# A change to a kernel

A Trainium2 kernel in Tile. Each change is traced through the code before it is run; then its result is given, and at the end why.

## The inputs

From the reference program:

~~~python
D_MODEL = 1024
BATCH = 1
SEQ = 256
DEPTH = 2
HEAD_DIM = 64
EPS = 1e-6
MLA_HEADS = 8
MLA_NOPE = 64
MLA_ROPE = 32
MLA_V = 64
Q_LORA = 384
KV_LORA = 256
ROPE_THETA = 10000.0
Q_BLOCK = 128
DIL_HEADS = 8
DIL_PATTERNS = ((128, 1), (512, 4), (2048, 16))
DIL_BLOCK = max(w // d for (w, d) in DIL_PATTERNS)
MOBA_HEADS = 16
MOBA_BLOCK = 256
MOBA_TOPK = 3
MOBA_QCHUNK = 16
D_FF = 4 * D_MODEL
PLE_DIM = 256
N_EVEN = (DEPTH + 1) // 2
N_ODD = DEPTH // 2
EVEN_IN = Q_LORA + KV_LORA + MLA_ROPE + 3 * DIL_HEADS * HEAD_DIM
EVEN_MIX = MLA_HEADS * MLA_V + DIL_HEADS * HEAD_DIM
ODD_MIX = MOBA_HEADS * HEAD_DIM
GRID_W = 64
CTX_LEN = 256
CONV_W = 1024
CONV_K = 3
N_HEADS = 8
N_KV_HEADS = 2
HEAD_DIM_2 = 128
GROUP = N_HEADS // N_KV_HEADS
ROPE_AXIS_DIM = HEAD_DIM_2 // 2
ROPE_PAIRS = ROPE_AXIS_DIM // 2
ATTN_SCALE = HEAD_DIM_2 ** -0.5
GLA_HEADS = 4
GLA_DK = D_MODEL // 2
GLA_DV = D_MODEL
GLA_DKH = GLA_DK // GLA_HEADS
GLA_DVH = GLA_DV // GLA_HEADS
GLA_RANK = 16
def setup_inputs(seed=0):
    out = dict(first_inputs(seed))
    for name, value in second_inputs(seed + 1).items():
        if name != "x":
            out[name + "_2"] = value
    return out
def setup_inputs(seed=0):
    import zlib
    import numpy as np
    out = dict(_drawn_inputs(seed))
    spreads = {}
    factors = {'e_cq_norm': 8.0,
     'e_ckv_norm': 5.026,
     'e_qn_nope': 8.0,
     'e_qn_rope': 8.0,
     'e_kn_nope': 8.0,
     'e_kn_rope': 8.0,
     'e_dil_qn': 5.114,
     'e_dil_kn': 5.759,
     'o_qn': 7.651,
     'o_kn': 5.922,
     'ple_norm': 6.004,
     'g_pre_2': 3.747,
     'g_post_2': 7.265,
     'q_norm_g_2': 200.0,
     'k_norm_g_2': 200.0,
     'b_decay_fwd_2': 64.0,
     'b_decay_bwd_2': 64.0,
     'gla_norm_g_2': 200.0,
     'b_gate_2': 8.0}
    for name, (base, spread) in spreads.items():
        noise = np.random.default_rng([zlib.crc32(name.encode()), seed]).standard_normal(out[name].shape)
        drawn = base * np.exp(spread * noise) if base else spread * noise
        out[name] = jnp.asarray(drawn.astype(out[name].dtype))
    for name, factor in factors.items():
        out[name] = (out[name] * factor).astype(out[name].dtype)
    return out
~~~

## The kernel

This version passes the check below. Parts that the changes do not touch are left out, as marked.

~~~python
import math
from contextlib import ExitStack
from itertools import chain
import numpy as np
import concourse.bass as bass
import concourse.tile as tile
from concourse import mybir
from concourse._compat import with_exitstack
F32 = mybir.dt.float32
F32R = mybir.dt.float32r
I32 = mybir.dt.int32
AF = mybir.ActivationFunctionType
OP = mybir.AluOpType
X = mybir.AxisListType.X
PSUM = bass.MemoryType.PSUM
BIG = 1e30
EPS = 1e-6
P = 128
D = 1024
MM512 = 0.22
MLA_SCALE = 96.0 ** -0.5
TWO_PI = 2.0 * math.pi
def _bits(v, grid):
    return math.floor(v / grid + 0.5) * grid
def _pi_parts():
    parts, rest = [], TWO_PI
    for g in (2.0 ** -4, 2.0 ** -11, 2.0 ** -18, 2.0 ** -25):
        q = _bits(rest, g)
        parts.append(q)
        rest -= q
    parts.append(rest)
    return parts
def _wrap_parts(e):
    from decimal import Decimal, getcontext
    getcontext().prec = 60
    pi2 = 2 * Decimal("3.14159265358979323846264338327950288419716939937510582097494")
    v = Decimal(2) ** e
    r = v - (v / pi2).to_integral_value() * pi2
    r = float(r)
    hi = _bits(r, 2.0 ** -6)
    return hi, r - hi
MASKS = 7
TAIL_FROM = 1
# ... lines 44 to 50 stand in the diff
def make_consts():
    c = {}
    s = np.arange(P)[:, None]
    t = np.arange(P)[None, :]
    f = np.float32
    u = np.zeros((P, 5, P), f)
    u[:, 0] = np.eye(P, dtype=f)
    u[:, 1] = (s <= t) / 16.0
    u[:, 2] = (s >= t) / 16.0
    u[:, 3] = (s > t) / 16.0
    u[:, 4] = (s < t) / 16.0
    c["c_mats"] = u.reshape(P, 5 * P)
    lm = np.zeros((P, MASKS, P), np.int32)
    for l in range(MASKS):
        b = P >> l
        lm[:, l] = ((s // b) == (t // b)) & ((s // (b // 2)) != (t // (b // 2)))
    c["c_lmask"] = lm.reshape(P, MASKS * P)
    q = np.arange(P)[:, None] + P
    k = np.arange(2 * P)[None, :]
    dist = q - k
    c["c_mcausal"] = np.where(dist >= 0, 0.0, -BIG).astype(f)
    cnt = (dist <= 128).astype(int) + (dist % 4 == 0).astype(int) + (dist % 16 == 0).astype(int)
    cnt = np.where(dist >= 0, cnt, 0)
    with np.errstate(divide="ignore"):
        c["c_mdil"] = np.where(cnt > 0, 8.0 * np.log(np.maximum(cnt, 1)), -BIG).astype(f)
    kp = np.arange(256, dtype=np.float64)[None, :]
    sl8 = 2.0 ** (-8.0 * np.arange(1, 9) / 8)[:, None]
    sl16 = 2.0 ** (-8.0 * np.arange(1, 17) / 16)[:, None]
    c["c_alibi"] = np.concatenate([sl8.astype(f) * kp * 8, sl16.astype(f) * kp * 8], 0).astype(f).reshape(1, 24 * 256)
    n = np.arange(256)
    fr = (10000.0 ** (-np.arange(32, dtype=f) * f(2.0) / f(64))).astype(f)
    ar = ((n // 64).astype(f)[:, None] * fr).astype(f)
    ac = ((n % 64).astype(f)[:, None] * fr).astype(f)
# ... lines 84 to 112 left out
def layout(inp):
# ... lines 114 to 123 left out
    o["rows"] = np.concatenate([a[n].reshape(-1) for n, _ in ROWS]).reshape(1, NROW)
# ... lines 125 to 149 left out
class Kern:
# ... lines 151 to 157 left out
        self.ps = pool("ps", 1, space=PSUM)
# ... lines 159 to 163 left out
    def sb(self, tag, shape, bufs=1, dt=F32):
        self.nuid += 1
        return self.big.tile(shape, dt, name=f"{tag}_{self.nuid}", tag=tag, bufs=bufs)
# ... lines 167 to 174 left out
        return self.ps.tile([P, 512], F32, name=f"mm_{self.nuid}", tag="mm", bufs=4)
    def tpbank(self):
        self.nuid += 1
        return self.ps.tile([P, 512], F32, name=f"tp_{self.nuid}", tag="sh", bufs=4)
    def atbank(self):
        self.nuid += 1
        return self.ps.tile([P, 512], F32, name=f"at_{self.nuid}", tag="sh", bufs=4)
# ... lines 182 to 184 left out
    def load_consts(self):
        nc, i, cp = self.nc, self.i, self.cp
        g = lambda n, shape, dt=F32: cp.tile(shape, dt, name=n)
# ... lines 188 to 194 left out
        self.pos = g("pos", [P, 2], I32)
# ... lines 196 to 207 left out
    def unit(self, w, r0, kc, c0, n, tr=False):
# ... lines 209 to 217 left out
        for k0 in range(0, kc, per):
            kk = min(per, kc - k0)
            for n0 in range(0, n, wide):
                hi, lo = (self.wp.tile([P, 1024], F32R, name=f"w{a}{u}_{k0}_{n0}", tag=f"w{a}", bufs=4)[:, :kk * wide]
# ... lines 222 to 228 left out
    def tr_mm(self, ps, hi, lo, x):
        for j, (h, l) in enumerate(zip(hi, lo)):
            nk, m = h.shape[1:]
            for k in range(nk):
                self.mm3(ps[:m, j], h[:, k], l[:, k], x.hi[:, k], x.lo[:, k], k == 0, k == nk - 1)
    def mm3(self, ps, sh, sl, mh, ml, first, last):
        mm = self.nc.tensor.matmul
        mm(ps, sl, mh, start=first, stop=False)
        mm(ps, sh, ml, start=False, stop=False)
        mm(ps, sh, mh, start=False, stop=last)
    def gemm_nat(self, x, w, blocks, cb, nk=8, r0=0, final=False):
        for b, (c0, n) in enumerate(blocks):
            banks = [self.mmbank() for _ in range(2)]
            kc = min(nk, 2 * (1024 // n))
            for k0 in range(0, nk, kc):
                kk = min(kc, nk - k0)
                hi, lo = self.unit(w, r0 + k0 * P, kk, c0, n)
                per = 1024 // n
                end = k0 + kk == nk
                order = [(k1, t) for k1 in range(0, kk, per) for t in range(2)]
                if final and end and b == len(blocks) - 1:
                    order.sort(key=lambda o: o[1])
                for j, (k1, t) in enumerate(order):
                    for k in range(k1, min(kk, k1 + per)):
                        a = (slice(None), k0 + k, slice(t * P, (t + 1) * P))
                        self.mm3(banks[t][:, :n], x.hi[a], x.lo[a], hi[k], lo[k],
                                 k0 + k == 0, k0 + k == nk - 1)
                    if end and all(q != t for _, q in order[j + 1:]):
                        cb(b, t, banks[t][:, :n], c0, n)
                yield (kk * 6 * MM512 * n / 512, 0)
    def gemm_tr(self, x, w, c0, cb, nk=8, width=256):
        hi, lo = self.unit(w, 0, nk, c0, width, tr=True)
        bank = self.mmbank()
        ps = bank.rearrange("p (a b) -> p a b", a=2)
# ... lines 263 to 275 stand in the diff
            nc.vector.tensor_mul(z, y, y)
            nc.vector.scalar_tensor_tensor(z, z, -0.5, a, op0=OP.mult, op1=OP.mult)
            nc.vector.scalar_tensor_tensor(y, z, 1.5, y, op0=OP.add, op1=OP.mult)
        return y
    def xpair(self, s):
# ... lines 281 to 286 stand in the diff
            ps = self.tpbank().rearrange("p (a b) -> p a b", a=2)
            for c in range(n):
                for t in range(2):
                    self.nc.tensor.transpose(ps[:, c, t * P:(t + 1) * P],
# ... lines 291 to 297 stand in the diff
            T = self.sb
            xb = T(tag + "B", [P, 2, D])
            ntag = "mr"
        else:
            tag = f"n{s}"
            ntag = "ntmp"
            xb = T("tm", [P, 2, D])
        p = self.xpair(s)
        if ms is None:
            ms = T(tag + "ms", [P, 2, 2], bufs=2)
            for t in range(2):
                for b in range(2):
# ... lines 310 to 316 stand in the diff
        for k in range(8):
            ps = banks[k // 2][:, k % 2]
            if isinstance(gain, tuple):
                A, B = gain
                tmp = T(ntag, [P, 256], bufs=2)
                nc.vector.tensor_scalar(tmp, ps, A[:, k:k + 1], B[:, k:k + 1], op0=OP.mult, op1=OP.add)
                nc.scalar.activation(p.hi[:, k], ps, AF.Identity, bias=B[:, k:k + 1], scale=A[:, k:k + 1])
                nc.vector.tensor_sub(p.lo[:, k], tmp, p.hi[:, k].bitcast(F32))
            else:
                nc.scalar.mul(p.hi[:, k], ps, gain[:, k:k + 1])
                nc.vector.scalar_tensor_tensor(p.lo[:, k], ps, gain[:, k:k + 1],
                                               p.hi[:, k].bitcast(F32), op0=OP.mult, op1=OP.subtract)
        return p
    def split_psum(self, p, c0, n, ps):
        nc = self.nc
        nc.scalar.copy(p.hi[:, c0:c0 + n], ps[:, :n])
        nc.vector.tensor_sub(p.lo[:, c0:c0 + n], ps[:, :n], p.hi[:, c0:c0 + n].bitcast(F32))
    def split_sb(self, p, c0, n, src, scale=None):
        nc = self.nc
        if scale is not None:
            nc.scalar.mul(p.hi[:, c0:c0 + n], src, scale)
            nc.vector.scalar_tensor_tensor(p.lo[:, c0:c0 + n], src, scale, p.hi[:, c0:c0 + n].bitcast(F32),
                                           op0=OP.mult, op1=OP.subtract)
            return
        nc.scalar.copy(p.hi[:, c0:c0 + n], src)
        nc.vector.tensor_sub(p.lo[:, c0:c0 + n], src, p.hi[:, c0:c0 + n].bitcast(F32))
    def rope1(self):
        nc, v = self.nc, self.nc.vector
        t = self.cp.tile([P, 10, 32], F32, name="ropew")
        T = lambda k: t[:, k]
        V3 = lambda k: t[:, k].rearrange("p (a b) -> p a b", a=2)
        pf = self.cp.tile([P, 2], F32, name="posf")
# ... lines 349 to 352 left out
        ts, stt, tt = v.tensor_scalar, v.scalar_tensor_tensor, v.tensor_tensor
        def rnd(dst, src, s):
            ts(dst, src, s, M, op0=OP.mult, op1=OP.add)
# ... lines 356 to 360 left out
        stt(b, m, -2.0 ** 16, ang, op0=OP.mult, op1=OP.add)
        rnd(m1, m, 2.0 ** -8)
        stt(m0, m1, -2.0 ** 8, m, op0=OP.mult, op1=OP.add)
        stt(s, m0, c0h, b, op0=OP.mult, op1=OP.add)
        stt(s, m1, c1h, s, op0=OP.mult, op1=OP.add)
        ts(low, m0, c0l, None, op0=OP.mult)
        stt(low, m1, c1l, low, op0=OP.mult, op1=OP.add)
        tt(k, s, low, op=OP.add)
        rnd(k, k, 1.0 / TWO_PI)
        pp = _pi_parts()
        for q in pp[:3]:
            stt(s, k, -q, s, op0=OP.mult, op1=OP.add)
        tt(s, s, low, op=OP.add)
        for q in pp[3:]:
            stt(s, k, -q, s, op0=OP.mult, op1=OP.add)
        lim = float(np.nextafter(np.float32(math.pi), np.float32(0)))
        ts(s, s, lim, -lim, op0=OP.min, op1=OP.max)
        nc.scalar.activation(b, s, AF.Abs)
        ts(b, b, -1.0, math.pi / 2, op0=OP.mult, op1=OP.add)
# ... lines 380 to 397 left out
    def head_rstd(self, src, tag, nh, hd, out, o0, dim, sq):
        nc = self.nc
        for t in range(2):
            nc.vector.tensor_reduce(out[:, t, o0:o0 + nh], sq[:, t], axis=X, op=OP.add)
# ... lines 402 to 419 left out
    def attn1(self, qT, kT, v, mask, scale, out, h0):
        nc = self.nc
        sm = self.sb("sm", [P, 2, 384], bufs=2)
        mx = self.sb("mx", [P, 4, 4], bufs=2)
# ... lines 424 to 426 left out
        for h in range(2):
# ... lines 428 to 431 left out
            for t in range(2):
                nk = P * (t + 1)
                j = h * 2 + t
                nc.vector.tensor_tensor_reduce(sl(h, t), bank[:, t * P:t * P + nk], mask[:, 256 - nk:], 1.0, -3e38,
                                               OP.add, OP.max, m[:, j:j + 1])
            nc.vector.tensor_scalar(nb[:, h * 2:h * 2 + 2], m[:, h * 2:h * 2 + 2], -scale, None, op0=OP.mult)
            for t in range(2):
                j = h * 2 + t
                nc.scalar.activation(sl(h, t), sl(h, t), AF.Exp, bias=nb[:, j:j + 1], scale=scale,
                                     accum_out=su[:, j:j + 1])
        nc.vector.reciprocal(ri, su)
        ob = self.atbank()[:, :256].rearrange("p (h t d) -> p h t d", h=2, t=2)
        for h in range(2):
            tp = self.tpbank()
            for b in range(3):
                nc.tensor.transpose(tp[:, b * P:(b + 1) * P], sm[:, h, b * P:(b + 1) * P], self.ident)
            pT = self.sb("pT", [P, 3, P], bufs=3)
            pv = tp[:, :384].rearrange("p (a b) -> p a b", a=3)
            if h % 2:
                nc.vector.tensor_copy(pT, pv)
            else:
                nc.scalar.copy(pT, pv)
            mm = nc.tensor.matmul
            mm(ob[:, h, 0], pT[:, 0], v(0, h), start=True, stop=True)
            mm(ob[:, h, 1], pT[:, 1], v(0, h), start=True, stop=False)
            mm(ob[:, h, 1], pT[:, 2], v(1, h), start=False, stop=True)
        rb = ri.rearrange("p (h t) -> p h t", h=2).unsqueeze(3).to_broadcast([P, 2, 2, 64])
        for t in range(2):
            nc.vector.tensor_tensor(out[:, t, h0:h0 + 2], ob[:, :, t], rb[:, :, t], op=OP.mult)
    def hsum(self):
        self.hms = self.sb("hms", [P, 2, 2], bufs=2)
    def add_h(self, h, last=True):
        def cb(b, t, ps, c0, n):
            self.nc.vector.tensor_add(h[:, t, c0:c0 + n], h[:, t, c0:c0 + n], ps)
            if last:
                self.square(h, self.hms, b, t, ps)
        return cb
# ... lines 469 to 475 stand in the diff
        def cb0(b, t, ps, c0, n):
            scr = self.sb("mscr", [P, 512])
            if b == 0:
                nc.scalar.activation(scr[:, :384], ps, AF.Square, accum_out=ms[:, 0, t:t + 1])
                nc.vector.tensor_copy(zq[:, t], ps)
            else:
                nc.scalar.activation(scr[:, :256], ps[:, :256], AF.Square, accum_out=ms[:, 1, t:t + 1])
                nc.scalar.activation(scr[:, 256:288], ps[:, 256:288], AF.Square, accum_out=ms[:, 2, t:t + 1])
                nc.vector.tensor_copy(zk[:, t], ps)
# ... lines 485 to 490 stand in the diff
        msb = self.sb("mmsb", [P, 2, 16])
        def cb1(b, t, ps, c0, n):
            if b < 2:
                scr = self.sb("mscr", [P, 512])
                nc.scalar.copy(zqk[:, b, t], ps)
                nc.scalar.activation(scr, ps, AF.Square)
                nc.vector.tensor_reduce(msb[:, t, b * 8:b * 8 + 8], scr.rearrange("p (h d) -> p h d", d=64), axis=X, op=OP.add)
            else:
                nc.vector.tensor_copy(zv[:, t], ps)
        dil = self.gemm_nat(xp, i["e_w_in"], [(672, 512), (1184, 512), (1696, 512)], cb1)
        yield (next(dil)[0], L1)
        self.rope1()
        rk = self.rstd(ms[:, 1], 2, 256, "mk")
        rr = self.rstd(ms[:, 2], 2, 32, "mr")
        rq = self.rstd(ms[:, 0], 2, 384, "mq")
        ck4 = self.sb("E2", [P, 2, 2, 256], dt=F32R)
        cq4 = self.sb("E3", [P, 2, 3, 256], dt=F32R)
        cq, ck = Pair(cq4[:, 0], cq4[:, 1]), Pair(ck4[:, 0], ck4[:, 1])
        for t in range(2):
            nc.vector.tensor_scalar(zk[:, t, :256], zk[:, t, :256], rk[:, t:t + 1], None, op0=OP.mult)
        for t in range(2):
            nc.vector.tensor_scalar(zk[:, t, 256:], zk[:, t, 256:], rr[:, t:t + 1], None, op0=OP.mult)
            nc.vector.tensor_scalar(zq[:, t], zq[:, t], rq[:, t:t + 1], None, op0=OP.mult)
        for z, nk, p, g in ((zk, 2, ck, "e_ckv_norm"), (zq, 3, cq, "e_cq_norm")):
            def evac(c0, n, ps):
                for c in range(n):
                    k = c0 + c
                    gc = self.col(g, k)
                    nc.scalar.mul(p.hi[:, k], ps[:, c], gc)
                    nc.vector.scalar_tensor_tensor(p.lo[:, k], ps[:, c], gc, p.hi[:, k].bitcast(F32),
                                                   op0=OP.mult, op1=OP.subtract)
            self.transposed([z[:, 0], z[:, 1]], nk, evac)
        lo, hi = slice(0, 16), slice(16, 32)
        tt = nc.vector.tensor_tensor
        krot = self.sb("mkrot", [P, 2, 2, 32])
        for t in range(2):
# ... lines 527 to 530 left out
            tt(krot[:, t, 0], krot[:, t, 0], krot[:, t, 1], op=OP.add)
        for pe, _ in dil:
# ... lines 533 to 535 left out
        msk = self.sb("mmsk", [P, 2, 8])
        def cbk(b, t, ps, c0, n):
            scr = self.sb("mscr", [P, 512])
            p4 = ps.rearrange("p (h d) -> p h d", d=128)
            nc.scalar.copy(kv[:, t, b * 4:b * 4 + 4], p4)
            nc.scalar.activation(scr[:, :256].rearrange("p (h d) -> p h d", d=64), p4[:, :, 0:64], AF.Square)
            nc.vector.tensor_reduce(msk[:, t, b * 4:b * 4 + 4], scr[:, :256].rearrange("p (h d) -> p h d", d=64), axis=X, op=OP.add)
        yield from self.gemm_nat(ck, i["e_w_ukv"], [(0, 512), (512, 512)], cbk, nk=2)
        q = self.sb("E2", [P, 2, 768])
        q4 = q.rearrange("p t (h d) -> p t h d", d=96)
        msq = self.sb("mmsq", [P, 2, 16])
        def cbq(b, t, ps, c0, n):
            scr = self.sb("mscr", [P, 512])
            nh = n // 96
            nc.scalar.copy(q[:, t, c0:c0 + n], ps)
            nc.scalar.activation(scr[:, :n], ps, AF.Square)
            s4 = scr[:, :n].rearrange("p (h d) -> p h d", d=96)
            nc.vector.tensor_reduce(msq[:, t, b * 4:b * 4 + nh], s4[:, :, 0:64], axis=X, op=OP.add)
            nc.vector.tensor_reduce(msq[:, t, 8 + b * 4:8 + b * 4 + nh], s4[:, :, 64:96], axis=X, op=OP.add)
# ... lines 555 to 559 left out
        mixed = self.sb("mB", [P, 2, 16, 64])
# ... lines 561 to 563 left out
        rk8 = self.rstd(msk.rearrange("p t j -> p (t j)"), 16, 64, "mh2").rearrange("p (t j) -> p t j", t=2)
        nc.vector.tensor_scalar(msq[:, :, 8:16], msq[:, :, 8:16], 2.0, None, op0=OP.mult)
        r = self.rstd(msq.rearrange("p t j -> p (t j)"), 32, 64, "mh").rearrange("p (t j) -> p t j", t=2)
        go = ROFF["e_qn_nope"]
        gqn = self.rows[:, go:go + 64].unsqueeze(1).to_broadcast([P, 8, 64])
        go = ROFF["e_kn_nope"]
        gkn = self.rows[:, go:go + 64].unsqueeze(1).to_broadcast([P, 8, 64])
        bq = lambda j, a, w: self.rq[:, j, a, w].unsqueeze(1).to_broadcast([P, 8, 16 if w != slice(None) else 32])
        for t in range(2):
            tt(q4[:, t, :, 0:64], q4[:, t, :, 0:64], r[:, t, 0:8].unsqueeze(2).to_broadcast([P, 8, 64]), op=OP.mult)
            tt(q4[:, t, :, 64:96], q4[:, t, :, 64:96], r[:, t, 8:16].unsqueeze(2).to_broadcast([P, 8, 32]), op=OP.mult)
            rot = self.sb("mr", [P, 8, 32], bufs=2)
# ... lines 576 to 579 left out
            tt(q4[:, t, :, 64:96], q4[:, t, :, 64:96], rot, op=OP.add)
            tt(ka[:, t, :, 0:64], kv[:, t, :, 0:64], rk8[:, t].unsqueeze(2).to_broadcast([P, 8, 64]), op=OP.mult)
            tt(ka[:, t, :, 0:64], ka[:, t, :, 0:64], gkn, op=OP.mult)
            nc.vector.tensor_copy(ka[:, t, :, 64:96], krot[:, t, 0].unsqueeze(1).to_broadcast([P, 8, 32]))
        for g in range(1, 4):
            yield from dils[g]
        for g in range(4):
            qT = self.sb("qT", [96, 2, 256], bufs=2)
            kT = self.sb("kT", [96, 2, 256], bufs=2)
# ... lines 589 to 593 left out
    def norm_heads(self, z, ms, nh, hd, tag):
        nc = self.nc
        c = self.sb(tag + "c", [P, 32], bufs=1)
        nc.vector.tensor_copy(c[:, :2 * nh].rearrange("p (t j) -> p t j", t=2), ms)
        r = self.rstd(c[:, :2 * nh], 2 * nh, hd, tag).rearrange("p (t j) -> p t j", t=2)
        for t in range(2):
            nc.vector.tensor_tensor(z[:, t], z[:, t], r[:, t].unsqueeze(2).to_broadcast([P, nh, hd]), op=OP.mult)
    def alibi_heads(self, q, k, v, h0, a0, gq, gk, mask, mixed, o0):
        nc = self.nc
        qT = self.sb("qT", [96, 2, 256], bufs=2)
        kT = self.sb("kT", [96, 2, 256], bufs=2)
# ... lines 605 to 616 left out
    def odd(self, h):
# ... lines 618 to 620 left out
        z = [self.sb(f"E{j}", [P, 2, 16, 64]) for j in range(3)]
        ms = self.sb("mmso", [P, 2, 2, 16])
        scr = self.sb("mscr", [P, 512])
        mixed = self.sb("mB", [P, 2, 16, 64])
        for half in range(2):
            def cb(b, t, ps, c0, n):
                hs = slice(half * 8, half * 8 + 8)
                p3 = ps.rearrange("p (h d) -> p h d", d=64)
                if b < 2:
                    nc.scalar.copy(z[b][:, t, hs], p3)
                    nc.scalar.activation(scr, ps, AF.Square)
                    nc.vector.tensor_reduce(ms[:, b, t, hs], scr.rearrange("p (h d) -> p h d", d=64), axis=X, op=OP.add)
# ... lines 633 to 635 left out
        for half in range(2):
            hs = slice(half * 8, half * 8 + 8)
            for b in range(2):
                self.norm_heads(z[b][:, :, hs], ms[:, b, :, hs], 8, 64, f"mh{b}")
# ... lines 640 to 645 left out
    def ff(self, h, l):
# ... lines 647 to 654 left out
        for g in range(4):
            u = Pair(self.sb(f"E{g % 2 * 2}", [P, 8, 256], dt=F32R), self.sb(f"E{g % 2 * 2 + 1}", [P, 8, 256], dt=F32R))
            for j in range(4):
                def cb(ps):
                    r = self.sb("mr", [P, 2, 256], bufs=2)
# ... lines 660 to 667 left out
    def ple(self, h, l):
        nc, i = self.nc, self.i
        xp = self.norm_pair(h, "m", self.col("ple_norm", l * 8, 8), self.hms)
        praw = self.sb("mscr", [P, 2, 256])
        nc.sync.dma_start(praw, i["pT"][l].rearrange("(c p) t -> p c t", p=P))
        pp2 = self.sb("E1", [P, 2, 2, 256], dt=F32R)
        pp = Pair(pp2[:, 0], pp2[:, 1])
        self.split_sb(pp, 0, 2, praw)
        proj = self.sb("E0", [P, 2, D])
# ... lines 677 to 680 left out
        def cbg(b, t, ps, c0, n):
            s = self.sb("mr", [P, 512], bufs=2)
            nc.scalar.activation(s, ps, AF.Tanh, scale=0.5)
            nc.vector.scalar_tensor_tensor(s, s, 1.0, proj[:, t, c0:c0 + n], op0=OP.add, op1=OP.mult)
            nc.vector.tensor_add(h[:, t, c0:c0 + n], h[:, t, c0:c0 + n], s)
            self.square(h, self.hms, b, t, s)
# ... lines 687 to 702 left out
    def ada(self, l):
        nc, i = self.nc, self.i
        ft = lambda tag, shape, bufs=1: self.fp.tile(shape, F32, name=f"{tag}{l}_{self.uid()}", tag=tag, bufs=bufs)
        for part, n in ((1, "sc"), (0, "sh"), (2, "gt")):
            for half in range(2):
                c0 = half * 512
                rows = ft("f2", [4, 512], 3)
                bias = ft("fb", [4, 512], 2)
                nc.sync.dma_start(bias, i["bada"][l, part][:, c0:c0 + 512])
                ps = self.mmbank()[:4]
                for k0 in (0, 4):
                    hi, lo = self.unit(i["w_ada_2"][l], k0 * P, 4, part * D + c0, 512)
# ... lines 715 to 722 left out
                if part == 2:
                    gp = ft("fb", [4, 512], 2)
                    nc.sync.dma_start(gp, i["g_post_2"][l:l + 1, c0:c0 + 512].to_broadcast([4, 512]))
                    nc.vector.tensor_mul(rows, rows, gp)
                    for s in range(1 if l else 2):
# ... lines 728 to 730 left out
                        g = ft("f2", [P, 512], 3)
                        nc.vector.tensor_copy(g, ps)
                        nc.sync.dma_start(self.gdram[l, s][:, c0:c0 + 512], g)
                else:
# ... lines 735 to 738 left out
                    if part == 1:
                        g = self.col("g_pre_2", l * 8 + half * 4, 4).unsqueeze(1).to_broadcast([P, 2, 4])
                        nc.vector.scalar_tensor_tensor(self.mod[:, l, 0, :, half * 4:half * 4 + 4], p3, 1.0, g, op0=OP.add, op1=OP.mult)
# ... lines 742 to 747 left out
    def ada_setup(self):
        nc = self.nc
        self.mod = self.cp.tile([P, 2, 2, 2, 8], F32, name="mod")
        cv = self.cp.tile([P, 3, 8, 2], F32, name="cvf")
        self.cvec = self.cp.tile([P, 8, 4], F32R, name="cvec")
        for s, n in enumerate(("c_2", "c_ctx_2")):
            c = self.col(n, 0, 8)
            nc.scalar.activation(cv[:, 0, :, s], c, AF.Tanh, scale=0.5)
            nc.vector.scalar_tensor_tensor(cv[:, 1, :, s], cv[:, 0, :, s], 1.0, c, op0=OP.add, op1=OP.mult)
        nc.vector.tensor_scalar(cv[:, 1], cv[:, 1], 0.5, None, op0=OP.mult)
        o = COFF["b_gate_2"]
        nc.vector.tensor_scalar(self.cols[:, o:o + 48], self.cols[:, o:o + 48], 0.5, None, op0=OP.mult)
        nc.vector.tensor_copy(self.cvec[:, :, 0:2], cv[:, 1])
        nc.vector.tensor_sub(self.cvec[:, :, 2:4], cv[:, 1], self.cvec[:, :, 0:2].bitcast(F32))
    def tick(self, pe):
        self.credit += pe * self.rate
        while self.bg and self.credit > 0:
            try:
                self.tc.cur_priority -= AHEAD
                try:
                    self.credit -= next(self.bg[0])
                finally:
                    self.tc.cur_priority += AHEAD
# ... lines 771 to 774 left out
    def flush(self):
        while self.bg:
            for _ in self.bg[0]:
# ... lines 778 to 780 left out
        hi, lo = self.unit(self.i["w_in_2"][l], 0, 8, c0, width, tr=True)
        for s, x in xs:
            ps = self.mmbank().rearrange("p (a b) -> p a b", a=2)
            self.tr_mm(ps, hi, lo, x)
            cb(s, ps)
        self.tick(len(xs) * 24 * MM512 / 2 * (2 if width > P else 1))
    def proj_nat(self, l, c0, n, xs, cb):
        banks = {}
        kc = 2048 // n
        for k0 in range(0, 8, kc):
            hi, lo = self.unit(self.i["w_in_2"][l], k0 * P, kc, c0, n)
            for s, x in xs:
                for t in range(2):
                    if (s, t) not in banks:
                        banks[s, t] = self.mmbank()
                for k1 in range(0, kc, 1024 // n):
                    for t in range(2):
                        for k in range(k1, k1 + 1024 // n):
                            a = (slice(None), k0 + k, slice(t * P, (t + 1) * P))
                            self.mm3(banks[s, t][:, :n], x.hi[a], x.lo[a], hi[k], lo[k], k0 + k == 0, k0 + k == 7)
            if k0 + kc < 8:
                self.tick(len(xs) * kc * 6 * MM512 * n / 512)
        for (s, t), b in banks.items():
            cb(s, t, b[:, :n])
        self.tick(len(xs) * kc * 6 * MM512 * n / 512)
    def spill(self, l, s, name, k0, tile3):
        n = tile3.shape[1]
        self.nc.sync.dma_start(self.scr[l, s, name][:, k0:k0 + n], tile3)
    def ctx_input(self, src):
        nc, V, A = self.nc, self.nc.vector, self.nc.scalar
        ft = lambda tag, shape, bufs: self.fp.tile(shape, F32, name=f"{tag}_{self.uid()}", tag=tag, bufs=bufs)
        p = self.xpair(1)
# ... lines 813 to 823 stand in the diff
                for c in range(4):
                    nc.tensor.transpose(ps[:, c], x[:, (c0 + c) * P:(c0 + c + 1) * P], self.ident)
                y = ft("f2", [P, 4, P], 3)
                m = lambda j: self.mod[:, 0, j, 1, c0:c0 + 4].unsqueeze(2).to_broadcast([P, 4, P])
                V.tensor_tensor(y, ps, m(0), op=OP.mult)
                V.tensor_tensor(y, y, m(1), op=OP.add)
                h, l = (z[:, c0:c0 + 4, t * P:(t + 1) * P] for z in (p.hi, p.lo))
                A.copy(h, y)
                V.tensor_sub(l, y, h.bitcast(F32))
        return p
    def ctx_proj(self, src):
        nc, V, A = self.nc, self.nc.vector, self.nc.scalar
        x = self.ctx_input(src)
        yield 2
        ft = lambda tag, shape, bufs: self.fp.tile(shape, F32, name=f"{tag}_{self.uid()}", tag=tag, bufs=bufs)
        w = self.i["w_in_2"][0]
        def nat(name, c0, d0, n, eng):
            def cb(b, t, ps, c, m):
                y = ft("f2", [P, 512], 3)
                (A.copy if eng else V.tensor_copy)(y[:, :n], ps)
                nc.sync.dma_start(self.cz[name][:, t, d0:d0 + n], y[:, :n])
            yield sum(pe for pe, _ in self.gemm_nat(x, w, [(c0, n)], cb))
        P2 = lambda ps: ps.rearrange("p a b -> p (a b)")
        def r(ps):
            y = ft("f2", [P, 512], 3)
            V.tensor_copy(y[:32, :256], ps[:32, 0])
            nc.sync.dma_start(self.cz["r"], y[:32, :256])
        def gq(c):
            def cb(ps):
                y = ft("f2", [P, 512], 3)
                A.mul(y, P2(ps), P ** -0.5)
                nc.sync.dma_start(self.cz["gq"][:, c * 512:(c + 1) * 512], y)
# ... lines 856 to 879 left out
    def evacs(self, l, s, T):
        nc, V, A = self.nc, self.nc.vector, self.nc.scalar
        def conv(c):
            st = {}
            def e_c(ps):
                st["v"] = T("cv", [P, 2, 256])
                A.copy(st["v"], ps)
            def e_x(ps):
# ... lines 888 to 892 left out
                for j in range(2):
                    w = [self.col("conv_w_2", (l * 3 + k) * 8 + c * 2 + j) for k in range(3)]
                    A.mul(v[:, j], u[:, j, 0:256], w[0])
                    V.scalar_tensor_tensor(v[:, j], u[:, j, 1:257], w[1], v[:, j], op0=OP.mult, op1=OP.add)
                    V.scalar_tensor_tensor(v[:, j], u[:, j, 2:258], w[2], v[:, j], op0=OP.mult, op1=OP.add)
            def e_b(ps):
                V.tensor_tensor(st["v"], ps, st["v"], op=OP.mult)
            def e_z(ps):
                z = T("zt", [P, 2, 256])
                A.activation(z, ps, AF.Tanh, scale=0.5)
                V.scalar_tensor_tensor(z, z, 1.0, ps, op0=OP.add, op1=OP.mult)
# ... lines 904 to 906 left out
        def silu(name, c):
            def e(ps):
                z = T("zt", [P, 2, 256])
                A.activation(z, ps, AF.Tanh, scale=0.5)
                V.scalar_tensor_tensor(z, z, 1.0, ps, op0=OP.add, op1=OP.mult)
                self.spill(l, s, name, c * 2, z)
            return e
        def gate(j, c):
            def e(ps):
                z = T("zt", [P, 2, 256])
                for a in range(2):
                    A.activation(z[:, a], ps[:, a], AF.Tanh, scale=0.5,
# ... lines 919 to 922 left out
    def layer_tables(self, l):
        nc = self.nc
        tt = nc.vector.tensor_tensor
        T = {}
        for n in ("q", "k"):
# ... lines 928 to 930 left out
            tt(t[:, 0], self.rope2[:, 0], g.unsqueeze(1).to_broadcast([P, 2, P]), op=OP.mult)
# ... lines 932 to 939 left out
    def rope_apply(self, z, t, tab, nh, rot):
# ... lines 941 to 944 left out
        for a in range(2):
            for e in range(2):
                tt(r5[:, :, a, e], z5[:, :, a, 1 - e], s4[:, a, e].unsqueeze(1).to_broadcast([P, nh, 32]), op=OP.mult)
        tt(z, z, tab[:, 0, t].unsqueeze(1).to_broadcast([P, nh, P]), op=OP.mult)
        tt(z, z, rot, op=OP.add)
    def conv_units(self, l, xs):
        ev = {s: self.evacs(l, s, self.zt)["conv"] for s, _ in xs}
# ... lines 952 to 955 left out
    def dense2(self, l, lat, ctx):
# ... lines 957 to 963 left out
        n_ = lambda b: f"{b}_{l}_{self.nuid}"
        def T(tag, shape, bufs=1, dt=F32):
            self.nuid += 1
            return d.tile(shape, dt, name=n_(tag), tag=tag, bufs=bufs)
# ... lines 968 to 972 left out
        scr = T("scr", [P, 512])
        spilled = l == 0
        def k_sq(s, t, src):
            nc.scalar.activation(scr[:, :256], src, AF.Square)
            nc.vector.tensor_reduce(kms[:, s, 2 * t:2 * t + 2], scr[:, :256].rearrange("p (h d) -> p h d", h=2), axis=X, op=OP.add)
        def k_finish(s, kn, rot):
            r = self.rstd(kms[:, s], 4, P, f"k{s}", pool=T).rearrange("p (t h) -> p t h", t=2)
            nc.vector.tensor_tensor(kn, kn, r.unsqueeze(3).to_broadcast([P, 2, 2, P]), op=OP.mult)
# ... lines 981 to 1000 left out
        def ctx_q(b):
# ... lines 1002 to 1004 left out
            for t in range(2):
                nc.scalar.activation(scr, qn[:, t].rearrange("p h d -> p (h d)"), AF.Square)
                nc.vector.tensor_reduce(qms[:, 4 * t:4 * t + 4], scr.rearrange("p (h d) -> p h d", h=4), axis=X, op=OP.add)
# ... lines 1008 to 1024 left out
        kn = {s: T("T8" if s else "T9", [P, 2, 2, P]) for s, _ in both}
# ... lines 1026 to 1031 left out
        for s, _ in both:
            k_finish(s, kn[s], rot)
        def q_block(b):
            qn = T("T0", [P, 2, 4, P])
            qms = T("qms", [P, 8], bufs=2)
            def cbq(s, t, ps):
                nc.scalar.copy(qn[:, t], ps.rearrange("p (h d) -> p h d", h=4))
                nc.scalar.activation(scr, ps, AF.Square)
                nc.vector.tensor_reduce(qms[:, 4 * t:4 * t + 4], scr.rearrange("p (h d) -> p h d", h=4), axis=X, op=OP.add)
# ... lines 1041 to 1044 left out
        for s, _ in both:
# ... lines 1046 to 1050 left out
        def gla_pair(hp):
            gi = {s: T(f"N{s}", [P, 2, 768]) for s, _ in both}
            kq = {s: T(f"kq{s}", [P, 2, 512]) for s, _ in some}
# ... lines 1054 to 1064 left out
            for s, _ in reversed(both):
                self.bg.append(self.gla(l, s, hp, gi[s], kq.get(s), rT[s], s in full, fin))
        ev = {s: self.evacs(l, s, self.zt) for s in range(2)}
        def units(kind, n, c0, cs=range(4), j=None):
            for c in cs:
                xs = late(n)
                es = {s: ev[s][kind](n if j is None else j, c) for s, _ in xs}
# ... lines 1072 to 1086 left out
    def attn2(self, l, s, b, qn, qms, kT, vv, tabs):
        nc, T = self.nc, self.T2
        mm, tr = self.behind(nc.tensor.matmul), self.behind(nc.tensor.transpose)
        scale = P ** -0.5
        r = self.rstd(qms, 8, P, "q2", pool=T).rearrange("p (t h) -> p t h", t=2)
        qT = T("T3" if s else "T4", [P, 4, 256])
        rot = T("T2", [P, 4, 256])
        for t in range(2):
            nc.vector.tensor_tensor(qn[:, t], qn[:, t], r[:, t].unsqueeze(2).to_broadcast([P, 4, P]), op=OP.mult)
# ... lines 1096 to 1110 left out
        for h2 in range(2):
            ob = self.atbank().rearrange("p (a q) -> p a q", a=2)
            for hh in range(2):
# ... lines 1114 to 1118 left out
                for t in range(2):
# ... lines 1120 to 1122 left out
                    nc.vector.tensor_scalar(ng[:, t:t + 1], m[:, t:t + 1], -scale, None, op0=OP.mult)
                    nc.scalar.activation(e[:, t, :nk], ps[:, :nk], AF.Exp, bias=ng[:, t:t + 1], scale=scale,
                                         accum_out=su[:, t:t + 1])
# ... lines 1126 to 1142 left out
    def gla(self, l, s, hp, gi, kq, rT, out, fin):
        nc, T = self.nc, self.T2
        V, A, mm = nc.vector, nc.scalar, self.behind(nc.tensor.matmul)
# ... lines 1146 to 1152 left out
        for f in range(2):
# ... lines 1154 to 1157 left out
            A.activation(lf, ps, AF.Abs)
            V.tensor_scalar(lm[:, f], ps, 0.0, None, op0=OP.min)
        A.activation(la, la, AF.Exp, scale=-1.0)
        A.activation(la, la, AF.Ln, bias=1.0)
        V.tensor_tensor(la.rearrange("p f t d -> p f (t d)"), lm, la.rearrange("p f t d -> p f (t d)"), op=OP.subtract)
        yield 2.5
        if out:
# ... lines 1165 to 1169 left out
            A.copy(kq[:, 0], ps)
        bc = T("T3", [P, 2, 4, P])
        for f in range(2):
# ... lines 1173 to 1177 left out
            (V.tensor_copy if f else A.copy)(bc[:, f], ps.rearrange("p (j t) -> p j t", j=4))
        eb = T("T4", [P, 2, 4, P])
        A.activation(eb, bc, AF.Exp)
        ks = T("T5", [P, 2, 2, 256])
        for f in range(2):
# ... lines 1183 to 1185 left out
            A.activation(ks[:, f], ps.rearrange("p (t d) -> p t d", t=2), AF.Exp)
            V.tensor_tensor(ks[:, f], ks[:, f], gk, op=OP.mult)
        yield 4
        S = {}
        if s == 0:
            S[0, 0], S[1, 1] = fin[hp]
        stt = T(f"S{s}", [P, 4 if s and out else 2, 2, 256])
        def update(f, t, dst):
# ... lines 1194 to 1196 left out
            if (f, t) in S:
                for h in range(2):
                    dcy = eb[:, f, h * 2 + t, (127 if f == 0 else 0):(128 if f == 0 else 1)]
                    V.scalar_tensor_tensor(dst[:, h], S[f, t][:, h], dcy, ps[:, h], op0=OP.mult, op1=OP.add)
            else:
                A.copy(dst, ps)
        for f in range(2):
            t0, t1 = (0, 1) if f == 0 else (1, 0)
            update(f, t0, stt[:, f])
            S[f, t1] = stt[:, f]
            if s == 1:
                update(f, t1, stt[:, 2 + f if out else f])
        if s == 1:
            fin[hp] = (stt[:, 2], stt[:, 3]) if out else (stt[:, 0], stt[:, 1])
# ... lines 1211 to 1218 left out
        ps = self.tpbank().rearrange("p (j t) -> p j t", j=4)
        for j in range(4):
            mm(ps[:, j], kq[:, 0, j * P:(j + 1) * P], kq[:, 1, j * P:(j + 1) * P], start=True, stop=True)
        V.scalar_tensor_tensor(att, ps, 2.0, self.ident.unsqueeze(1).to_broadcast([P, 4, P]), op0=OP.mult, op1=OP.mult)
        yield 2
        bf, cb = (bc[:, f].rearrange("p j t -> p (j t)") for f in range(2))
        for lv in range(MASKS):
            B = P >> lv
# ... lines 1227 to 1236 left out
            A.activation(E, E, AF.Exp)
# ... lines 1238 to 1241 left out
            V.copy_predicated(att, self.lmask[:, lv].unsqueeze(1).to_broadcast([P, 4, P]), ps)
            yield 3.2
        on = T("T9", [P, 2, 512])
        ms = T("gms", [P, 4], bufs=2)
        for t in range(2):
            ps = self.atbank()
            for h in range(2):
# ... lines 1249 to 1256 left out
                A.activation(on[:, t, h * 256:(h + 1) * 256], o, AF.Square, accum_out=ms[:, t * 2 + h:t * 2 + h + 1])
            V.tensor_copy(on[:, t], ps)
        r = self.rstd(ms, 4, 256, "g2", pool=T)
# ... lines 1260 to 1265 left out
        for c0 in (0, 2):
            ps = self.tpbank().rearrange("p (a b) -> p a b", a=2)
            for c in range(2):
                for t in range(2):
                    tr(ps[:, c, t * P:(t + 1) * P], on[:, t, (c0 + c) * P:(c0 + c + 1) * P])
                A.mul(st[:, c0 + c], ps[:, c], self.col("gla_norm_g_2", l * 2 + c))
        self.spill(l, s, "gla", hp * 4, st)
        yield 2
    def branch_input(self, l, s, j, T):
        a, z = (("conv", None), ("att", "za"), ("gla", "zg"))[j]
        ld = lambda n, k0: self.load(T("lp", [P, 2, 256], bufs=4), self.scr[l, s, n][:, k0:k0 + 2])
# ... lines 1277 to 1284 left out
    def branches2(self, l, s, T, ready=None, after=None):
        nc, i = self.nc, self.i
        V, A = nc.vector, nc.scalar
        ld = lambda n, k0: self.load(T("ld", [P, 2, 256], bufs=4), self.scr[l, s, n][:, k0:k0 + 2])
        S = T("S", [P, 8, 256])
        Sp = Pair(T("sh", [P, 8, 256], dt=F32R), T("sl", [P, 8, 256], dt=F32R))
        if ready is None:
            ready = self.branch_input(l, s, 0, T)
        for j, w in enumerate(("w_br_conv_2", "w_br_attn_2", "w_br_gla_2")):
            for pr in ready:
                pass
            ready = self.branch_input(l, s, j + 1, T) if j < 2 else after
            for c in range(4):
                hi, lo = self.unit(i[w][l], 0, 8, c * 256, 256, tr=True)
                ps = self.mmbank().rearrange("p (a b) -> p a b", a=2)
                self.tr_mm(ps, hi, lo, pr)
                g = ld(f"g{j}", c * 2)
                o = S[:, c * 2:c * 2 + 2]
                V.scalar_tensor_tensor(g if j else o, g, 1.0, ps, op0=OP.add, op1=OP.mult)
                if j:
                    V.tensor_tensor(o, o, g, op=OP.add)
                if j == 2:
                    self.split_sb(Sp, c * 2, 2, o, 0.5)
                if ready is not None:
                    next(ready)
        tm = T("tm", [P, 2, D])
        G = self.load(T("G", [P, D]), self.gdram[l, s])
        ms = T("pms", [P, 2, 2], bufs=2)
        for b in range(2):
            banks = [self.mmbank() for _ in range(2)]
            for k0 in (0, 4):
                hi, lo = self.unit(i["w_out_2"][l], k0 * P, 4, b * 512, 512)
                for k1, t in ((0, 0), (2, 0), (0, 1), (2, 1)) if b and k0 else ((0, 0), (0, 1), (2, 0), (2, 1)):
                        for k in range(k1, k1 + 2):
                            a_ = (slice(None), k0 + k, slice(t * P, (t + 1) * P))
# ... lines 1320 to 1326 stand in the diff
        V = self.nc.vector
# ... lines 1328 to 1334 stand in the diff
                if l == 0:
                    self.square(x, self.hms, b, t, tm[:, t, c])
                if dst is not None:
                    self.nc.sync.dma_start(dst[:, t, c], x[:, t, c])
        return x
    def load(self, t, src):
        self.nc.sync.dma_start(t, src)
        return t
    def norm2(self, l, s, x, T):
        return self.norm_pair(x, None, (self.mod[:, l, 0, s], self.mod[:, l, 1, s]), self.hms, T=T, s=s)
    def block2(self, dram, xs_dram):
        nc, i = self.nc, self.i
        tc = self.tc
        self.bg, self.credit, self.rate = [], 0.0, RATE
        xp = {0: self.xp0, 1: self.xp1}
        for l in range(2):
            def T(tag, shape, bufs=1, dt=F32):
                self.nuid += 1
                return self.dp.tile(shape, dt, name=f"{tag}_{l}_{self.nuid}", tag=tag, bufs=bufs)
            with tc.tile_pool(name=f"d{l}", bufs=1) as self.dp:
                self.lmask = T("lmask", [P, MASKS, P], dt=I32)
                self.rope2 = T("T9", [P, 2, 2, P])
                nc.sync.dma_start(self.rope2, i["c_rope2"].rearrange("p (c t d) -> p c t d", c=2, t=2))
                nc.sync.dma_start(self.lmask, i["c_lmask"].rearrange("p (a b) -> p a b", a=MASKS))
                self.dense2(l, xp[0], xp[1])
            with tc.tile_pool(name=f"b{l}", bufs=1) as self.dp:
                ctx_in = self.branch_input(0, 1, 0, T) if l == 0 else None
                x = self.post2(l, 0, *self.branches2(l, 0, T, after=ctx_in), xs_dram[0][l], T, xs_dram[0][l + 1])
                self.dump(f"x{l}", x)
                if l == 0:
                    xp[0] = self.norm2(1, 0, x, T)
                    x = self.post2(0, 1, *self.branches2(0, 1, T, ready=ctx_in), xs_dram[1][0], T)
                    xp[1] = self.norm2(1, 1, x, T)
                    self.conv_units(1, [(0, xp[0])])
    def run(self):
        nc, i, tc = self.nc, self.i, self.tc
        with tc.tile_pool(name="dram", bufs=1, space=bass.MemoryType.DRAM) as dram:
            tok = lambda a: a.rearrange("(t p) d -> p t d", p=P)
            dt = lambda n: dram.tile([P, 2, D], F32, name=n)
            xs_dram = {0: {0: dt("xl0"), 1: dt("xl1"), 2: tok(self.out)}, 1: {0: tok(i["ctx_2"])}}
            with tc.tile_pool(name="b1", bufs=1) as big, tc.tile_pool(name="fill", bufs=1) as fp:
                self.big, self.fp = big, fp
                self.scr = {(l, s, n): dram.tile([P, 8, 256], F32, name=f"scr{l}{s}{n}")
                            for l in range(2) for s in range(2 - l) for n in ("conv", "att", "gla", "za", "zg", "g0", "g1", "g2")}
                self.cz = {n: dram.tile(sh, F32, name=f"cz_{n}") for n, sh in
                           (("k", [P, 2, 512]), ("q", [P, 2, D]), ("gk", [P, 2, 512]), ("gv", [P, 2, D]), ("gq", [P, D]), ("r", [32, 256]))}
                h = self.sb("h", [P, 2, D])
# ... lines 1382 to 1384 left out
                self.gdram = {(l, s): dram.tile([P, D], F32, name=f"gdram{l}{s}") for l in range(2) for s in range(2)}
                def filler():
                    first = self.ada(0)
                    for _ in range(8):
# ... lines 1389 to 1417 left out
def kernel(**inputs):
# ... lines 1419 to 1422 left out
    ins = {n: nc.dram_tensor(f"in_{n}", a.shape, mybir.dt.from_np(a.dtype), kind="ExternalInput").ap()
           for n, a in arrays.items()}
    out = nc.dram_tensor("out_0", (256, D), F32, kind="ExternalOutput").ap()
# ... lines 1426 to 1428 left out
    return r.results[0]["out_0"].reshape(1, 256, D)
~~~

## The check

Each version is built for the chip and then run in the instruction-level simulator with its race detector on. The run must end, and the outputs must be finite and agree with the reference within bounds. A version can fail by a data race, a semaphore race, a deadlock, NaN or inf, wrong values, a read of memory that it has not written, or a refusal by the build. The simulator fills memory that was never written with NaN and refuses most reads of bytes that still belong to an earlier tile. Tile gives a tile its slot at its first write; tiles of one tag take their slots in the order in which the code first writes them, while other ready work may be reordered; a deadlock over slots is found when the kernel is built. The race detector takes semaphore waits and drains, with what follows from them, as order. Queue order serves between TensorE's matmuls and transposes, except in the row-tile case below; on another engine it does not order a compute instruction's write after an earlier compute instruction's read, whatever the distance. It also counts as data races, when nothing orders them, two engines on one PSUM bank and 32-partition quadrant, reads included; two matmuls from different row tiles of one tiling mode into one bank and quadrant; and two Pool instructions in which different Q7 cores both read or both write the same 16 partitions, the cores being counted from each operand's start partition. A wait on an engine's compute instruction covers its earlier compute instructions. Most reads of SBUF or PSUM bytes last written under another tensor's name are refused, padding included.

## Change 1, to the kernel above

~~~diff
--- before.py
+++ after.py
@@ -44,7 +44,7 @@
 RATE = 1.0
 LATF = 1.4
 BEHIND = 0
-AHEAD = 0
+AHEAD = 50
 L0, L1 = 1.5, 1.8
 FEDP = False
 PRE = ("conv",)
@@ -263,13 +263,10 @@
         self.tr_mm(ps, hi, lo, x)
         cb(ps)
         return (nk * 6 * MM512 / 2 * max(1, width // P) / 1.0, 0)
-    def rstd(self, ms, n, dim, tag, pool=None, two=False):
+    def rstd(self, ms, n, dim, tag, pool=None):
         nc = self.nc
         t = (pool or self.sb)(tag + "n", [P, 3, 32], bufs=2)
         a, y, z = (t[:, k, :n] for k in range(3))
-        if two:
-            nc.vector.tensor_add(a, ms[:, 0:1], ms[:, 1:2])
-            ms = a
         nc.vector.tensor_scalar(a, ms, 1.0 / dim, EPS, op0=OP.mult, op1=OP.add)
         nc.vector.tensor_scalar(y.bitcast(I32), a.bitcast(I32), -0.5, float(0x5f3759df), op0=OP.mult, op1=OP.add)
         for _ in range(3):
@@ -281,6 +278,18 @@
         return Pair(*(self.xq.tile([P, 8, 256], F32R, name=f"x{n}{s}_{self.uid()}", tag=f"x{n}{s}", bufs=1) for n in "hl"))
     def zt(self, tag, shape):
         return self.zp.tile(shape, F32, name=f"{tag}_{self.uid()}", tag=tag, bufs=2 if tag == "zt" else 1)
+    def rstd_row(self, ms, tag, pool=None):
+        nc = self.nc
+        t = (pool or self.sb)(tag + "r", [P, 4], bufs=4)
+        a, h, y, z = (t[:, k:k + 1] for k in range(4))
+        stt = nc.vector.scalar_tensor_tensor
+        stt(a, ms[:, 0:1], EPS, ms[:, 1:2], op0=OP.add, op1=OP.add)
+        nc.vector.tensor_scalar(y.bitcast(I32), a.bitcast(I32), -0.5, float(0x5f3759df), op0=OP.mult, op1=OP.add)
+        nc.vector.tensor_scalar(h, a, -0.5, None, op0=OP.mult)
+        for _ in range(3):
+            stt(z, y, h, y, op0=OP.mult, op1=OP.mult)
+            stt(y, z, 1.5, y, op0=OP.add, op1=OP.mult)
+        return y
     def transposed(self, nat, nk, evac):
         for c0 in range(0, nk, 2):
             n = min(2, nk - c0)
@@ -291,7 +300,7 @@
                                              nat[t][:, (c0 + c) * P:(c0 + c + 1) * P], self.ident)
             evac(c0, n, ps)
     def square(self, h, ms, b, t, scr):
-        self.nc.scalar.activation(scr, h[:, t, b * 512:(b + 1) * 512], AF.Square, accum_out=ms[:, b, t:t + 1])
+        self.nc.scalar.activation(scr, h[:, t, b * 512:(b + 1) * 512], AF.Square, scale=D ** -0.5, accum_out=ms[:, b, t:t + 1])
     def norm_pair(self, h, tag, gain, ms=None, T=None, s=0):
         nc = self.nc
         if T is None:
@@ -310,7 +319,7 @@
                     self.square(h, ms, b, t, xb[:, t, b * 512:(b + 1) * 512])
         banks = [self.tpbank().rearrange("p (a b) -> p a b", a=2) for _ in range(4)]
         for t in range(2):
-            r = self.rstd(ms[:, :, t], 1, D, tag, pool=T, two=True)
+            r = self.rstd_row(ms[:, :, t], tag, pool=T)
             nc.vector.tensor_scalar(xb[:, t], h[:, t], r[:, 0:1], None, op0=OP.mult)
             for k in range(8):
                 nc.tensor.transpose(banks[k // 2][:, k % 2, t * P:(t + 1) * P], xb[:, t, k * P:(k + 1) * P], self.ident)
@@ -469,7 +478,6 @@
     def even(self, h):
         nc, i = self.nc, self.i
         xp = self.norm_pair(h, "m", self.col("mix_norm", 0, 8))
-        self.ada_setup()
         zz = self.sb("mB", [P, 2, 672])
         zq, zk = zz[:, :, :384], zz[:, :, 384:]
         ms = self.sb("mms4", [P, 3, 2])
@@ -485,6 +493,7 @@
         for j, (pe, _) in enumerate(self.gemm_nat(xp, i["e_w_in"], [(0, 384), (384, 288)], cb0)):
             if j == 0:
                 self.load_more()
+                self.ada_setup()
             yield (pe, L0)
         zqk = self.sb("E0", [P, 2, 2, 512])
         zv = self.sb("E1", [P, 2, 512])
@@ -813,11 +822,11 @@
         for t in range(2):
             x = ft("f4", [P, D], 2)
             nc.sync.dma_start(x, src[:, t])
-            ms = ft("fms", [P, 2], 2)
+            ms = ft("fms", [P, 2, 1], 2)
             junk = ft("f4", [P, D], 2)
-            A.activation(junk, x, AF.Square, accum_out=ms[:, 0:1])
-            T = lambda tag, shape, bufs=1: ft(tag, shape, bufs)
-            r = self.rstd(ms[:, 0:1], 1, D, "fc", pool=T)
+            for b in range(2):
+                self.square(x.unsqueeze(1), ms, b, 0, junk[:, b * 512:(b + 1) * 512])
+            r = self.rstd_row(ms[:, :, 0], "fc", pool=lambda tag, shape, bufs=1: ft(tag, shape, bufs))
             V.tensor_scalar(x, x, r[:, 0:1], None, op0=OP.mult)
             for c0 in (0, 4):
                 ps = self.tpbank().rearrange("p (a b) -> p a b", a=4)
@@ -1320,7 +1329,7 @@
                             self.mm3(banks[t], Sp.hi[a_], Sp.lo[a_], hi[k], lo[k], k0 + k == 0, k0 + k == 7)
             for t, ps in enumerate(banks):
                 scr = T("scr", [P, 512])
-                A.activation(scr, ps, AF.Square, accum_out=ms[:, b, t:t + 1])
+                A.activation(scr, ps, AF.Square, scale=D ** -0.5, accum_out=ms[:, b, t:t + 1])
                 V.tensor_tensor(tm[:, t, b * 512:(b + 1) * 512], ps, G[:, b * 512:(b + 1) * 512], op=OP.mult)
         return tm, ms
     def post2(self, l, s, tm, ms, src, T, dst=None):
@@ -1328,7 +1337,7 @@
         x = self.load(T("x", [P, 2, D]), src)
         self.hms = T("hms", [P, 2, 2], bufs=2)
         for t in range(2):
-            r = self.rstd(ms[:, :, t], 1, D, "po", pool=T, two=True)
+            r = self.rstd_row(ms[:, :, t], "po", pool=T)
             for b in range(2):
                 c = slice(b * 512, b * 512 + 512)
                 V.scalar_tensor_tensor(x[:, t, c], tm[:, t, c], r[:, 0:1], x[:, t, c], op0=OP.mult, op1=OP.add)
~~~

### Trace

**Step 1. The hunks, in order.**
- H1: `AHEAD` 0 to 50; `tick` lowers `cur_priority` by it around `next(self.bg[0])`.
- H2: `rstd` loses `two` and its `tensor_add`.
- H3: new `rstd_row`; tag `tag + "r"`, `[P, 4]`, `bufs=4`; columns `a, h, y, z`; VectorE only.
- H4: `square` gains `scale=D ** -0.5`.
- H5: `norm_pair` calls `rstd_row(ms[:, :, t], tag, pool=T)`.
- H6, H7: `ada_setup()` moves from the start of `even` to just after `load_more()` at `j == 0`; touches `mod`, `cvf`, `cvec`, `cols`.
- H8: `ctx_input`: `fms` becomes `[P, 2, 1]`, two `square` calls into halves of `junk` (tag `f4`), `rstd_row` with tag `fcr`.
- H9: `branches2` Square gains the scale.
- H10: `post2` calls `rstd_row` with tag `por`.

**Step 2. H4, H9: the scale.** The Trainium skill, ScalarE: Activation LUTs, gives ACTIVATE as func(scale·in + bias). With D = 1024 the scale is 1/32, a power of two, so each element contributes x²/1024. `accum_out=ms[:, b, t:t + 1]` holds the half sum over 512 columns divided by 1024. Adding b = 0 and b = 1 gives the mean square.

Does any unscaled sum reach `rstd_row`? The writers of its inputs:
- `norm_pair` with `ms is None`: `self.square`.
- `self.hms`: `square` from `add_h`, `cbg` and `post2`.
- `pms`: H9.
- `fms`: H8.

All are scaled. Does a scaled sum reach the old `rstd`, which multiplies by `1.0 / dim`? Its callers take `mms4`, `msk`, `msq`, `kms`, `qms`, `gms` and the `norm_heads` sums, all written by direct `AF.Square` lines that the diff leaves alone. The two families stay apart.

**Step 3. H3: the arithmetic.**
- `stt(a, ms[:, 0:1], EPS, ms[:, 1:2], add, add)`: a = (ms0 + EPS) + ms1, the mean plus EPS. The old form gave (ms0 + ms1)/1024 + EPS.
- The seed line is identical in form: int view of `a` times −0.5 plus the magic constant, written to the int view of `y`.
- h = −0.5·a.
- `stt(z, y, h, y, mult, mult)`: z = (y·h)·y = −0.5·a·y².
- `stt(y, z, 1.5, y, add, mult)`: y = (z + 1.5)·y.

Worked with a = 4 and a seed near 0.483: trip 1 gives z = −0.4666, y = 0.4991; trip 2 gives z = −0.4982, y = 0.499998; trip 3 gives 0.5 to fp32. Three Newton trips, as before. With a = 1e-6 (an all-zero row): y ≈ 1000, y·h ≈ −5e-4, z ≈ −0.5, finite.

**Step 4. H3: operands and first writes.** The tile is fp32 SBUF, columns at bytes 0, 4, 8, 12, all element-aligned. Is `h` a legal scalar? It is `t[:, 1:2]`, shape `[P, 1]`, fp32, one pointer scalar, starting at partition 0 like both tensor inputs. The Trainium skill, VectorE: DVE Perf Modes, says the back end refuses `scalar_tensor_tensor` when the start partitions of SBUF inputs, pointer scalar included, differ; here all are 0. The same page warns that a `[P,1]` value used as the next op's scalar is stale without a semaphore. Every such value here is a tile operand under Tile's dependency tracking, outside any `tile_critical`.

Write before read: `a` by line one, read by lines two and three; `y` by the seed; `h` by line three, before the loop; `z` in each trip before its read. No column is read unwritten.

Shape of the inputs: `ms[:, :, t]` on `[P, 2, 2]` is `[P, 2]` with step 2; `[:, 0:1]` and `[:, 1:2]` are elements t and 2 + t. For t = 1 these are elements 1 and 3, that is `ms[:, 0, 1]` and `ms[:, 1, 1]`, the ones `square` writes for b = 0, 1.

**Step 5. H5, H10: tags and slots.** New tags are `mr`, `n0r`, `n1r`, `por`, `fcr`. Does `"m" + "r"` collide? It does: tag `"mr"` exists in pool `big`, as `ntag = "mr"`, `self.sb("mr", [P, 8, 32], bufs=2)` in `even`, `self.sb("mr", [P, 2, 256], bufs=2)` in `ff`, and `self.sb("mr", [P, 512], bufs=2)` in `ple`. `norm_pair(h, "m", ...)` sets `T = self.sb`, so `rstd_row` executes `self.big.tile([P, 4], ..., tag="mr", bufs=4)`.

The call order: `even` starts with `norm_pair(h, "m", ...)`, which makes the first `mr` tiles with `bufs=4` at t = 0 and t = 1. Later `rot = self.sb("mr", [P, 8, 32], bufs=2)` asks for the same tag in the same pool with `bufs=2`. The old tag was `"mn"`; `rstd(..., "mr")` makes `"mrn"`, which is distinct.

**Step 6. What the collision does.** Tiles of one tag share the slots, sized to the largest tile. The largest `mr` tile is `[P, 512]` fp32, 2048 bytes per partition. The tag now carries two slot counts, 4 and 2. Three cases:
- The builder requires one count per tag: refusal at the first `bufs=2` request in `even`.
- The count becomes 4: the tag takes 8192 bytes against 4096, a growth of 4 KiB per partition. The pool total cannot be formed, as allocations are left out.
- The count becomes 2: `r` at t = 0 is released after `tensor_scalar(xb[:, t], h[:, t], r[:, 0:1], ...)`; t = 1 takes the other slot. No cycle, since each `r` has that single outside reader.

The Trainium skill does not say how a tag with two counts is treated. What the printed lines establish is the disagreement itself: in the printed passing code every tag carries one count (`mm` 4, `sh` 4 in both `tpbank` and `atbank`, `mr` 2 throughout), and this change breaks that.

**Step 7. H6, H7: `ada_setup` moved.** It reads `self.col("c_2", ...)` and scales `cols` in place. Moving it behind `load_more()` only delays it; whatever was loaded before is still loaded. Who reads `cvec` and `mod`? `ada`, driven by `filler`. `ada_setup` now runs before `even`'s first `yield (pe, L0)`, as it did before. The driver that interleaves `filler` with `even` is left out. If the filler advances on yields, `cvec` is written first. Inside `gemm_nat` at j = 0, block (0, 384) has kc = 4, so two `mm` banks are open mid-group; `ada_setup` touches no PSUM.

**Step 8. H8: `ctx_input`.** `x.unsqueeze(1)` is `[P, 1, 1024]`; `h[:, 0, 0:512]` and `h[:, 0, 512:1024]` cover the row. `ms[:, b, 0:1]` writes both elements of `[P, 2, 1]`, and `ms[:, :, 0]` reads them. Tag `f4` has two slots: t = 0 holds `x` and `junk`; t = 1's `x` takes a slot when the first `x` or `junk` is released, after the transposes and squares. Same count of tiles as before, so no new slot cycle. `fcr` receives `bufs=4` in both trips.

**Step 9. H1.** Priority shifts only the order of ready work; the waits come from the tracked dependencies, and first writes within a tag keep code order. A slot deadlock would need a cycle that no printed line shows.

**Step 10. Forecast.** Arithmetic, operands, first writes and the moved setup close. The one open fault is tag `mr` in pool `big`, requested with `bufs=4` by `rstd_row` and `bufs=2` by `even`, `ff` and `ple`. It is present on every schedule and is met while the kernel is built, either as an inconsistent slot count or as 4 KiB more in a crowded pool. A pass remains possible if the mismatch is tolerated and the space is there. The forecast is a refusal by the build.

Verdict before the run: the build refuses it (chance of passing: 27 in 100).

### Result

The version was refused by the build.

~~~text
AssertionError: In a pool, same tags must have the same bufs, align_bytes and offset, but bufs 2 != 4 or align_bytes 32 != 32 or offset None != None for mr
  line 1406, in run: for pe, lat in self.block1(h):
  line 700, in block1: yield from self.even(h)
  line 584, in even: rot = self.sb("mr", [P, 8, 32], bufs=2)
  line 166, in sb: return self.big.tile(shape, dt, name=f"{tag}_{self.nuid}", tag=tag, bufs=bufs)
~~~

## Trying a fix

Step 5 found this: `rstd_row` builds `"mr"` from `"m"` and requests 4 buffers in pool `big`. The message's other count, 2, is `rot` at line 584. A repair must give the helper's tile an unshared tag; its suffix is the one place covering every caller.

~~~diff
--- before.py
+++ after.py
@@ -281,5 +281,5 @@
     def rstd_row(self, ms, tag, pool=None):
         nc = self.nc
-        t = (pool or self.sb)(tag + "r", [P, 4], bufs=4)
+        t = (pool or self.sb)(tag + "row", [P, 4], bufs=4)
         a, h, y, z = (t[:, k:k + 1] for k in range(4))
         stt = nc.vector.scalar_tensor_tensor
~~~

The tags become `mrow`, `n0row`, `n1row`, `porow` and `fcrow`, none of which another printed line requests, so `mr` keeps 2 buffers. Four tiles of 16 bytes per partition, even padded to 32, take less than the two 384-byte tiles of the old `mn`. The remaining risk is a second fault behind the refusal: the moved `ada_setup()` or the order under `AHEAD = 50`, both resting partly on left-out lines. A pass is likely. Chance of passing: 88 in 100.

The patched version passed the check.

The run confirms that the new suffix cures the fault for the check; it was not run on a chip. It gives up no part of the change, and no other printed place needs mending. It does not prove any hunk alone. "A repair must give the helper's tile an unshared tag" is too strong: `bufs=2` in `rstd_row` would also make the counts agree, though that was not tried.

## Why change 1 failed

Within one pool, every tile of one tag must carry the same `bufs`, `align_bytes` and `offset`; the assertion in the build states this rule, and it is tested when a tile is requested.

The `rot` line also stands in the passing kernel. There `norm_pair` called `rstd`, whose tag is `tag + "n"`, giving `mn`, so the printed requests for `mr` all carried one count.

On a chip. The build refuses this version, so no program exists and nothing reaches a chip.

The trace in hindsight. Step 5 decided it, and it named the `rot` line where the build stops. Step 7 is wrong in one point: it names `ada` as the reader of `mod`, but in the printed lines `ada` writes `mod`, and `ctx_input` and `norm2` read it; this has no bearing on the refusal. Step 2 says that the sums given to `rstd` are all written by `AF.Square` lines; in the printed lines `msk`, `msq`, `kms`, `qms` and the `norm_heads` sums are written by `tensor_reduce` over the unscaled squares, so its conclusion holds. Step 6's remark that every tag carries one count holds only within a pool: `sh` has 4 in the PSUM pool and 1 in `branches2`, which uses another pool. Step 6 left three cases open; the message settles the first, a required single count, and the 4 KiB alternative kept in step 10 never arose. Step 7 rested on the left-out driver of `filler`, and step 9 on the absence of a printed slot cycle. The patched version differs from the failing one only in the tag suffix, so its run supports the conclusions of steps 2 to 4 and 7 to 9 for the check, taken together. The trace named no second fault, and the run showed none.

To carry over. When a new helper builds a tile tag by joining a caller's prefix to a suffix, expand the string for every caller and compare it with the other tags of the same pool, literal or joined. A match with a different `bufs`, `align_bytes` or `offset` is refused by the build.
